# A change to a kernel

A Trainium2 kernel in raw Bass. Each change is traced through the code before it is run; then its result is given, and at the end why.

## The inputs

From the reference program:

~~~python
D_MODEL = 2048
BATCH = 1
SEQ = 256
DEPTH = 2
GRID_W = 64
N_MIXERS = 2
HEAD_DIM = 128
A_HEADS = 16
A_KV_HEADS = 4
ROPE_THETA = 10000.0
A_Q_BLOCK = 128
A_QKV_WIDTH = (A_HEADS + 2 * A_KV_HEADS) * HEAD_DIM
B_GROUPS = ((128, 1), (512, 4), (2048, 16))
B_HEADS_PER_GROUP = 8
B_Q_BLOCK = 64
B_WIDTH = len(B_GROUPS) * B_HEADS_PER_GROUP * HEAD_DIM
B_QKV_WIDTH = 3 * B_WIDTH
REL_BUCKETS = 32
REL_MAX_DISTANCE = 1024
D_FF = 5632
CONV_WIDTH = 3
EPS = 1e-6
NEG_INF = -1e30
N_A_LAYERS = (DEPTH + 1) // 2
N_B_LAYERS = DEPTH // 2
N_MIXERS_2 = 4
GROUP_WIDTH = D_MODEL // N_MIXERS_2
MIX_WIDTH = N_MIXERS_2 * GROUP_WIDTH
N_HEADS = GROUP_WIDTH // HEAD_DIM
Q_BLOCK = 128
RMS_EPS = 1e-6
NEG_INF_2 = -1e30
CMP_LEN = 32
CMP_STRIDE = 16
CMP_HIDDEN = HEAD_DIM
SEL_LEN = 64
SEL_TOPN = 16
WINDOW = 512
FORCED_BONUS = 1e6
MLA_Q_RANK = 384
MLA_KV_RANK = 128
MLA_NOPE = 128
MLA_ROPE = 64
MLA_V = 128
IN_WIDTH = sum(width for _, width in IN_SPLITS)
_drawn_inputs = setup_inputs
def setup_inputs(seed=0):
    out = dict(first_inputs(seed))
    for name, value in second_inputs(seed + 1).items():
        if name != "x":
            out[name + "_2"] = value
    return out
def setup_inputs(seed=0):
    import zlib
    import numpy as np
    out = dict(_drawn_inputs(seed))
    spreads = {}
    factors = {'a_q_gain': 8.0,
     'a_k_gain': 8.0,
     'mix_norm': 6.259,
     'conv_b': 3.063,
     'post_norm_g_2': 2.674,
     'nsa_cmp_pos_k_2': 55.004,
     'nsa_cmp_pos_v_2': 7.559,
     'mla_q_norm_g_2': 8.0,
     'mla_kv_norm_g_2': 8.0}
    for name, (base, spread) in spreads.items():
        noise = np.random.default_rng([zlib.crc32(name.encode()), seed]).standard_normal(out[name].shape)
        drawn = base * np.exp(spread * noise) if base else spread * noise
        out[name] = jnp.asarray(drawn.astype(out[name].dtype))
    for name, factor in factors.items():
        out[name] = (out[name] * factor).astype(out[name].dtype)
    return out
~~~

## The kernel

This version passes the check below. Parts that the changes do not touch are left out, as marked.

~~~python
from contextlib import ExitStack
import concourse.bass as bass
import numpy as np
from concourse import mybir
F32 = mybir.dt.float32
F32R = mybir.dt.float32r
ALU = mybir.AluOpType
ACT = mybir.ActivationFunctionType
AX_X = mybir.AxisListType.X
P = 128
TB = 2
S = TB * P
# ... lines 13 to 118 left out
    c.psum = ctx.enter_context(nc.psum_tensor("bank", [P, 8, 512], F32))
    c.bank = [c.psum[:, i, :] for i in range(8)]
# ... lines 121 to 187 left out
def three(pe, out, lh, ll, rh, rl, start, stop, skip=False):
    pe.matmul(out, lh, rh, start=start, stop=False, skip_group_check=skip)
    pe.matmul(out, lh, rl, start=False, stop=False, skip_group_check=skip)
    return pe.matmul(out, ll, rh, start=False, stop=stop, skip_group_check=skip)
def wide_high(c, pe, u, banks, k0):
    pe.wait_ge(c.w_high, u + 1)
    wh = split_view(c, u)[0]
    for i in range(2):
        for k in range(8):
            pe.matmul(banks[:, i, :], wh[:, k, i * P:(i + 1) * P], c.h[:, k0 + k, :, :].rearrange("p a n -> p (a n)"),
                      start=k0 + k == 0, stop=False, skip_group_check=True)
def wide_low(c, pe, u, banks, k0):
    pe.wait_ge(c.w_low, u + 1)
    wl = split_view(c, u)[1]
    for i in range(2):
        for k in range(8):
            ins = pe.matmul(banks[:, i, 0:S], wl[:, k, i * P:(i + 1) * P], c.hh[:, k0 + k, :],
                            start=False, stop=k0 + k == KT - 1, skip_group_check=True)
# ... lines 206 to 213 left out
def stage(c, keep=False):
    st = ExitStack()
    c.stages += 1
    tag = f"st{c.stages}_"
    def sb(name, shape, dt=F32):
        return st.enter_context(c.nc.sbuf_tensor(tag + name, shape, dt))
    before, c.sems = c.sems, ExitStack()
# ... lines 221 to 240 left out
class Boundary:
# ... lines 242 to 312 left out
    def idle_products(self, pe, n):
        c = self.c
        pe.wait_ge(c.o_squared, 8 * self.leaves() + 4)
        for _ in range(n):
            pe.matmul(self.bank(1, 0), c.hh[:, 0, 0:P], c.h[:, 1, :, :].rearrange("p a n -> p (a n)"), start=True, stop=True,
                      skip_group_check=True)
# ... lines 319 to 414 left out
        after, ahead = self.sums(dve, 0), self.sums(dve, 1)
# ... lines 416 to 445 left out
    def enter_pe(self, pe, s):
        if self.kind == "post":
            if s == 0:
                self.idle_products(pe, 13)
# ... lines 450 to 568 left out
        c, bank = self.c, self.c.bank[7]
# ... lines 570 to 589 left out
        c, bank = self.c, self.c.bank[7]
# ... lines 591 to 618 left out
    return act.activation(dst, src, ACT.Copy, scale=factor)
class Side:
    def __init__(self, wait=0, lag=2):
        self.wait, self.lag = wait, lag
        self.before, self.scalar, self.vector, self.jobs = None, {}, {}, {}
def qkv_product(c, consts, n_groups, per_group, take, loads, make_side):
# ... lines 625 to 628 left out
    with st:
# ... lines 630 to 632 left out
        first_in, first_high, first_low, eps_set = (sem(x) for x in ("first_in", "first_high", "first_low", "eps_set"))
# ... lines 634 to 636 left out
        side = make_side(sb, sem, taken, bound)
        own, turned, cleared = (sem(x) for x in ("own", "turned", "cleared"))
        jobs = [(g, job) for g in range(n_groups) for job in side.jobs.get(g, ())]
        first_late = n_groups - (1 if side.lag < per_group else 2)
        assert all(len(side.jobs.get(g, ())) <= 4 for g in range(first_late))
        left = {}
        block = st.enter_context(c.nc.Block())
        def group_before(j):
            g, rest = divmod(j - side.lag, per_group)
            return g - 1 if rest == 0 else -1
        def take_group(dve, g):
            dve.wait_ge(c.w_used, u0 + (g + 1) * per_group)
            bound.await_root(dve)
            for t in range(TB):
                take(dve, g, c.bank[4 + 2 * (g % 2) + t], t, bound).then_inc(taken, 1)
        @block.sync
        def _(sp):
            x = c.w["x"][0].rearrange("(t p) d -> p t d", p=P)
            def load_group(g):
                sp.dma_start(c.x[:, :, g * 512:(g + 1) * 512], x[:, :, g * 512:(g + 1) * 512]).then_inc(c.x_loaded[g], 16)
            sp.dma_start(c.ident[:, :], consts["ident"]).then_inc(g_loaded, 16)
            sp.dma_start(gain_rows[:, :], c.w["mix_norm"].rearrange("l (k p) -> (l k) p", p=P)).then_inc(g_loaded, 16)
            load_group(0)
            for i in range(2):
                sp.dma_start(first_raw[:, 2 * i:2 * i + 2, :], c.units[0][:, 2 * i:2 * i + 2, :]).then_inc(
                    c.arrived[0] if i else first_in, 16)
            for g in range(1, 4):
                load_group(g)
                load_unit(c, sp, g)
            load_unit(c, sp, 4)
            preload(c, sp, loads)
            for j in range(n):
                load_unit(c, sp, u0 + j + RAW)
        @block.scalar
        def _(act):
            def side_work(g):
                if g in side.scalar:
                    side.scalar[g](act)
            def take_jobs(group):
                for i, (g, job) in enumerate(jobs):
                    if g == group:
                        act.wait_ge(turned, i + 1)
                        take_job(act, job, c.bank[i % 4]).then_inc(cleared, 1)
            for name, at in (("ffn_norm", GAIN_FFN), ("pre_norm_g_2", GAIN_PRE)):
                act.dma_start(late_rows[at - GAIN_FFN:at - GAIN_FFN + 2 * KT, :],
                              c.w[name].rearrange("l (k p) -> (l k) p", p=P)).then_inc(late_loaded, 16)
            act.dma_start(late_rows[GAIN_END - GAIN_FFN:GAIN_END - GAIN_FFN + KT, :],
                          c.w["final_norm"].rearrange("(k p) -> k p", p=P)).then_inc(late_loaded, 16)
            act.wait_ge(eps_set, 1)
            act.activation(c.stat[:, 5, 0:1], c.eps[:, 0:1], ACT.Copy)
            act.wait_ge(g_taken, 1)
            for i in range(2):
                bound.high(act, 0, i)
                act.wait_ge(c.arrived[0] if i else first_in, 16)
                act.activation(c.high[0][:, halves[i]], c.raw[0][:, halves[i]], ACT.Copy).then_inc(c.w_high if i else first_high, 1)
            bound.high(act, 1)
            split_high(c, act, u0 + 1)
            bound.high(act, 2)
            for j in range(n):
                if j < n - 1:
                    split_high(c, act, u0 + j + AHEAD)
                if j == 0:
                    bound.high(act, 3)
                if j in (1, 2):
                    bound.square(act, 2 * j - 2)
                    bound.square(act, 2 * j - 1)
                if j == 3:
                    bound.root(act)
                if j % per_group == 0:
                    side_work(j // per_group - 1)
                take_jobs(group_before(j))
            side_work(n_groups - 1)
            for g in range(first_late, n_groups):
                take_jobs(g)
        @block.vector
        def _(dve):
            chain = Chain(dve, own)
            def side_work(g, i):
                if g in side.vector and 0 <= i < len(side.vector[g]):
                    if i == 0:
# ... lines 717 to 722 stand in the diff
            dve.wait_ge(g_taken, 1)
            for i in range(2):
                bound.low(dve, 0, i)
                dve.wait_ge(c.w_high if i else first_high, 1)
                dve.tensor_tensor(c.low[0][:, halves[i]], c.raw[0][:, halves[i]], c.high[0][:, halves[i]].bitcast(F32),
                                  ALU.subtract).then_inc(c.w_low if i else first_low, 1)
            bound.low(dve, 1)
            split_low(c, dve, u0 + 1)
            bound.low(dve, 2)
            for j in range(n):
                if j == 1:
                    bound.low(dve, 3)
                if j == 3:
                    dve.wait_ge(late_turned, 1)
                    dve.tensor_copy(c.gain[:, GAIN_FFN:], c.bank[2][:, 0:5 * KT]).then_inc(late_taken, 1)
                    dve.wait_ge(late_taken, 1)
                    first = c.gain[:, GAIN_PRE:GAIN_PRE + KT]
                    dve.tensor_tensor(first, first, c.gain[:, GAIN_END:GAIN_END + KT], ALU.mult)
                if j < n - 1:
                    split_low(c, dve, u0 + j + AHEAD)
                if j == 2:
                    bound.stats(dve)
                    side.before(chain)
                side_work(j // per_group - 1, j % per_group - side.wait)
                if j % per_group == per_group - 1:
                    take_group(dve, j // per_group)
            for i in range(len(side.vector.get(n_groups - 1, ()))):
                side_work(n_groups - 1, i)
            left[n_groups - 1] = chain.n
        @block.tensor
        def _(pe):
            def transposes(group):
                for i, (g, job) in enumerate(jobs):
                    if g == group:
                        pe.wait_ge(taken, 2 * (g + 1))
                        if left[g]:
                            pe.wait_ge(own, left[g])
# ... lines 760 to 768 stand in the diff
                for k in range(2):
                    kt = 4 * (u - u0) + k0 + k
                    for t in range(TB):
                        ins = three(pe, c.bank[4 + t][:, :], c.hh[:, kt, t * P:(t + 1) * P], c.hl[:, kt, t * P:(t + 1) * P],
                                    wh[:, k0 + k, :], wl[:, k0 + k, :], kt == 0, False)
                return ins
            pe.wait_ge(first_low, 1)
            first_products(u0, 0)
            pe.wait_ge(g_taken, 1)
            bound.turn(pe, 2)
            pe.wait_ge(c.w_low, 1)
            first_products(u0, 2).then_inc(c.w_used, 1)
            pe.wait_ge(c.w_low, 2)
            bound.await_chunks(pe, 4)
            first_products(u0 + 1, 0)
            bound.turn(pe, 3)
            first_products(u0 + 1, 2).then_inc(c.w_used, 1)
            for g in range(n_groups):
                if g >= 2:
                    pe.wait_ge(taken, 2 * (g - 1))
                if g == 1:
                    pe.wait_ge(late_taken, 1)
                for q in range(0 if g else 2, per_group):
                    u = u0 + g * per_group + q
                    if g == 0 and q == 3:
                        pe.wait_ge(late_loaded, 48)
                        pe.transpose(c.bank[2][:, 0:5 * KT], late_rows[:, :], c.ident[0:5 * KT, 0:5 * KT]).then_inc(late_turned, 1)
                    transposes(group_before(g * per_group + q))
                    pe.wait_ge(c.w_low, u + 1)
                    if g == 0:
                        bound.await_chunks(pe, 4 * q)
                    wh, wl = split_view(c, u)
                    for t in range(TB):
                        out = c.bank[4 + 2 * (g % 2) + t][:, :]
                        for k in range(4):
                            kt = 4 * q + k
                            ins = three(pe, out, c.hh[:, kt, t * P:(t + 1) * P], c.hl[:, kt, t * P:(t + 1) * P],
                                        wh[:, k, :], wl[:, k, :], kt == 0, kt == KT - 1)
                    ins.then_inc(c.w_used, 1)
            for g in range(first_late, n_groups):
                transposes(g)
    c.u0 += n
def out_product(c, per_group, bound=None):
    st, sb, sem = stage(c)
    u0 = c.u0
    n = 4 * per_group
    if bound:
        bound.unit = [u0 + (g + 1) * per_group - 1 for g in range(4)]
    with st:
        block = st.enter_context(c.nc.Block())
        def group_before(j, lag):
            g, rest = divmod(j - lag, per_group)
            return g - 1 if rest == 0 and g >= 1 else None
        @block.sync
        def _(sp):
            load_steps(c, sp, n)
        @block.scalar
        def _(act):
            split_high(c, act, u0 + 1)
            for j in range(n):
                if bound and group_before(j, 1) is not None:
                    bound.high(act, group_before(j, 1))
                if bound and group_before(j, 2) is not None:
                    bound.square(act, group_before(j, 2))
                if j < n - 1:
                    split_high(c, act, u0 + j + AHEAD)
        @block.vector
        def _(dve):
            def take(g):
                dve.wait_ge(c.w_used, u0 + (g + 1) * per_group)
                for t in range(TB):
                    cols = c.x[:, t, g * 512:(g + 1) * 512]
                    dve.tensor_tensor(cols, c.bank[SUM_BANK[g] + t], cols, ALU.add)
            split_low(c, dve, u0 + 1)
            for j in range(n):
                g = group_before(j, 0)
                if g is not None:
                    if bound:
                        bound.take(dve, g)
                    else:
# ... lines 849 to 856 left out
        def _(pe):
# ... lines 858 to 873 left out
def ffn(c, layer, enter, leave, scratch=None):
    st, sb, sem = stage(c)
    with st:
# ... lines 877 to 897 left out
        u0, _, slabs, _ = parts[-1]
# ... lines 899 to 901 left out
        def _(sp):
            for u0, s0, slabs, _ in parts:
# ... lines 904 to 906 left out
        def _(act):
# ... lines 908 to 960 left out
        def _(dve):
# ... lines 962 to 1029 left out
        def _(pe):
# ... lines 1031 to 1067 left out
def turn_stage(c, jobs):
    st, sb, sem = stage(c)
    with st:
# ... lines 1071 to 1073 left out
        def _(pe):
# ... lines 1075 to 1079 left out
        def _(act):
# ... lines 1081 to 1085 left out
def attention(c, units, joint=False, make_tables=None):
# ... lines 1087 to 1091 left out
    with st:
# ... lines 1093 to 1104 left out
        if tables:
            @block.sync
            def _(sp):
# ... lines 1108 to 1116 left out
        def _(pe):
# ... lines 1118 to 1165 left out
        def _(dve):
# ... lines 1167 to 1240 left out
        def _(act):
# ... lines 1242 to 1364 left out
class MixerB:
# ... lines 1366 to 1374 left out
    def run(self, enter, leave):
# ... lines 1376 to 1378 left out
        st, _, sem = stage(c)
        with st:
# ... lines 1381 to 1388 left out
            def _(sp):
                self.sync(sp)
            @block.scalar
            def _(act):
                self.scalar(act)
            @block.vector
            def _(dve):
                self.vector(dve)
            @block.tensor
            def _(pe):
# ... lines 1399 to 1615 left out
        bank, slot = 4 + 2 * (m % 2), self.slot(m)
# ... lines 1617 to 1684 left out
        before = self.out_step(s - 1)
# ... lines 1686 to 1711 left out
class Hybrid:
# ... lines 1713 to 1825 left out
    def run(self, ends, out):
# ... lines 1827 to 1830 left out
        st, _, sem = stage(c, keep=True)
# ... lines 1832 to 1837 left out
        with st:
# ... lines 1839 to 1846 left out
            def _(sp):
# ... lines 1848 to 1856 left out
            def _(act):
# ... lines 1858 to 1862 left out
            def _(dve):
# ... lines 1864 to 1870 left out
            def _(pe):
# ... lines 1872 to 1992 left out
    def pe_heads(self, pe, s):
# ... lines 1994 to 2010 left out
        for it in self.heads:
            b = it.n % 2
            if it.value_at == s:
# ... lines 2014 to 2019 left out
                if it.kind == "cmp":
                    ins = pe.matmul(half, it.value(0), self.prob_t[0:N_CMP, b, 0:S], start=it.first, stop=it.last,
                                    skip_group_check=True)
                else:
                    pe.matmul(half, it.value(0), self.prob_t[:, b, 0:S], start=it.first, stop=False,
                              skip_group_check=True)
                    ins = pe.matmul(half[:, P:S], it.value(1), self.prob_t[:, b, 2 * P:3 * P], start=False,
                                    stop=it.last, skip_group_check=True)
# ... lines 2028 to 2056 left out
    def pe_jobs(self, pe, s):
        c, bank = self.c, self.c.bank[3]
# ... lines 2059 to 2125 left out
        if s == F0 + 10:
            begin(17)
            pe.wait_ge(self.rotated, 5)
            pe.matmul(bank[0:H2, 0:S], self.f[:, 2, 1, :], self.strict[:, P:3 * P], start=True, stop=False,
                      skip_group_check=True)
            pe.matmul(bank[0:H2, 0:P], self.f[:, 2, 0, :], self.strict[:, 0:P], start=False, stop=True,
                      skip_group_check=True).then_inc(self.jobs, 1)
# ... lines 2133 to 2154 left out
        bank = 4 + 2 * (n % 2)
# ... lines 2156 to 2172 left out
        c, bank = self.c, self.c.bank[3]
# ... lines 2174 to 2303 left out
        bank = 4 + 2 * (n % 2)
# ... lines 2305 to 2400 left out
        c, bank = self.c, self.c.bank[3]
# ... lines 2402 to 2471 left out
def scoped(c, outer, tag):
    def sb(name, shape, dt=F32):
        return outer.enter_context(c.nc.sbuf_tensor(f"{tag}_{name}", shape, dt))
# ... lines 2475 to 2570 left out
~~~

## The check

Each version is built for the chip and then run in the instruction-level simulator with its race detector on. The run must end, and the outputs must be finite and agree with the reference within bounds. A version can fail by a data race, a semaphore race, a deadlock, NaN or inf, wrong values, a read of memory that it has not written, or a refusal by the build. The simulator fills memory that was never written with NaN and refuses most reads of bytes that still belong to an earlier tile.

## Change 1, to the kernel above

~~~diff
--- before.py
+++ after.py
@@ -717,6 +717,7 @@
                         dve.wait_ge(taken, 2 * (g + 1))
                     side.vector[g][i](chain)
                 left[g] = chain.n
+            dve.memset(c.h[:, 0, :, :].bitcast(F32).rearrange("p a n -> p (a n)"), 0.0)
             dve.memset(c.eps[:, :], EPS).then_inc(eps_set, 1)
             dve.wait_ge(g_turned, 1)
             dve.tensor_copy(c.gain[:, 0:2 * KT], c.bank[6][:, 0:2 * KT]).then_inc(g_taken, 1)
@@ -760,9 +761,17 @@
                         if i >= 4:
                             pe.wait_ge(cleared, i - 3)
                         transpose_job(c, pe, job, c.bank[i % 4]).then_inc(turned, 1)
+            def idle_products(n):
+                for _ in range(n):
+                    pe.matmul(c.bank[7][:, :], c.h[:, 0, 0, 0:P], c.h[:, 0, :, :].rearrange("p a n -> p (a n)"), start=True, stop=True,
+                              skip_group_check=True)
+            pe.wait_ge(eps_set, 1)
+            idle_products(4)
             pe.wait_ge(g_loaded, 32)
             pe.transpose(c.bank[6][:, 0:2 * KT], gain_rows[:, :], c.ident[0:2 * KT, 0:2 * KT]).then_inc(g_turned, 1)
+            idle_products(6)
             bound.turn(pe, 0)
+            idle_products(9)
             bound.turn(pe, 1)
             def first_products(u, k0):
                 wh, wl = split_view(c, u)
~~~

### Trace

1. Hunk 1 adds, on the vector queue just before the `eps_set` memset, a memset to 0.0 of `c.h[:, 0, :, :]`, seen as F32 and flattened. Hunk 2 adds, on the tensor queue, a helper writing `c.bank[7]` with stationary `c.h[:, 0, 0, 0:P]` and moving `c.h[:, 0, :, :]`. It adds `pe.wait_ge(eps_set, 1)` and four calls' worth before the gain transpose, six before `bound.turn(pe, 0)`, and nine between `bound.turn(pe, 0)` and `bound.turn(pe, 1)`.

2. What are the shapes? `wide_high` streams `c.h[:, k0 + k, :, :].rearrange("p a n -> p (a n)")` into a bank slice `banks[:, i, :]` of 512 columns, and `wide_low` uses `c.hh[:, k0 + k, :]` with S = 256 columns. So `c.h[:, k]` holds 2 x 256 values, apparently the high part then the low part, with `c.hh` and `c.hl` as its two halves. The definitions are left out. The new product is K=128, M=128, N=512 fp32, exactly 2 KiB, one bank. Both operands start at partition 0 in SBUF and share one dtype, so the shape is legal. The F32 bitcast of the memset output covers the same bytes; `.bitcast(F32)` already occurs on `c.high`.

3. Are the first four products fed with written data? Vector order is memset of `c.h`, then memset of `c.eps` with `.then_inc(eps_set, 1)`. The increment sits on the instruction after the producer, but the vector queue is strict FIFO with a drain between operations, so the zeros precede it. NaN from unwritten memory is closed. `eps_set` goes 0 to 1 once; scalar and tensor both wait for 1, so no semaphore race arises there.

4. Can the new wait deadlock? Before `eps_set`, the vector queue has only the two memsets. The tensor queue then waits `g_loaded` 32, fed by two sync DMAs of 16 each. Vector waits `g_turned`, incremented by the gain transpose after the four products, which wait for nothing else. No cycle.

5. Bank 7: the first product group writes `c.bank[4 + t]`, banks 4 and 5; the gain transpose uses bank 6. Group 1 writes banks 6 and 7 with its own start flag at kt == 0, later on the same in-order tensor queue. Old contents cannot leak into a sum. Whether the boundary's `turn` uses bank 7 is in left-out lines, and stays open.

6. Who writes `c.h[:, 0]` afterwards? First products read `c.hh[:, kt, ...]` and `c.hl[:, kt, ...]` with kt = 4 * 0 + 0 + 0 = 0, so real data must be there before `first_products(u0, 0)`. The writers are `bound.high(act, 0, i)` and `bound.low(dve, 0, i)`, with i = 0 covering the first part of chunk 0, hence tile 0.

7. Are the first ten products ordered ahead of those writers? Scalar starts `high(0, 0)` after `g_taken` and after chunk 0 is transposed. The transposes of `bound.turn(pe, 0)` follow all ten on the tensor queue, and MATMULs start and complete in program order, as the Trainium skill's tensor engine page states. Whatever signal `turn(pe, 0)` gives thus covers the ten.

8. Are the nine products after `turn(pe, 0)` ordered ahead as well? They are issued after the chunk 0 transposes. Scalar runs `act.wait_ge(g_taken, 1)`, then `bound.high(act, 0, 0)`, which needs chunk 0 only; chunk 1 is taken by the separate `bound.high(act, 1)` later. `g_taken` descends from the gain transpose, before the nine. None of the nine carries a semaphore increment, and the next increment able to cover them is in `bound.turn(pe, 1)`.

9. In machine terms: the last chunk 0 transpose raises the boundary's count; scalar writes tile 0 of `c.hh` while tensor streams `c.h[:, 0, :, :]`, 512 fp32 columns nine times. Vector's `bound.low(dve, 0, 0)` then writes tile 0 of `c.hl`, also within the moving operand. Reads by tensor and writes by scalar and vector share bytes with no wait between. The discarded product in bank 7 keeps values unharmed, yet the access pair is unordered.

10. Could `high` wait for chunk 1? Its body is left out. The split of chunk 0 into halves, waiting on `first_in` for half a unit, is made for an early start, which speaks against it.

11. Ranking: no build fault, hang or NaN shows; wrong values are unlikely. The forecast is a data race on `c.h[:, 0]` between the nine later idle products and `bound.high(act, 0, 0)`, followed by `bound.low(dve, 0, 0)`. The residual doubt lies in the unseen boundary waits.

Verdict before the run: it fails with a data race (chance of passing: 10 in 100).

### Result

The version failed with a data race.

~~~text
RaceCondition: Single-core race (core 0)
WRITE(h) without proper synchronization with prior op READ(h) which is PE instruction #28, but this WRITE is only synchronized with PE instructions through #19.
Prior Instruction I-624 :  PE Matmult out=[dt.float32@bank_set+3584:[[4096, 128], [1, 512]]] in=[dt.float32r@h_set:[[8192, 128], [1, 512]], dt.float32r@h_set:[[8192, 128], [1, 128]]] start_tensor_calc=True stop_tensor_calc=True tile_size=(128, 128) tile_position=(0, 0) 
Current Instruction I-131 : ACT Activation wait:S[x_turned]>=1 out=[dt.float32r@h_set:[[8192, 128], [1, 256]]] in=[dt.float32@bank_set:[[4096, 128], [1, 256]], 0, dt.float32@gain_set:[[112, 128], [1, 1]], 0] func=ActivationFunctionType.Copy 
~~~

## Trying a fix

Steps 8 and 9 found it: the ACT write of `h` waits for `x_turned` 1, which covers PE through #19, while the ninth late product, #28, still reads tile 0. The idle operand must be a tile written only after all nineteen products; chunk 3's `KT - 1` serves.

~~~diff
--- before.py
+++ after.py
@@ -718,5 +718,5 @@
                     side.vector[g][i](chain)
                 left[g] = chain.n
-            dve.memset(c.h[:, 0, :, :].bitcast(F32).rearrange("p a n -> p (a n)"), 0.0)
+            dve.memset(c.h[:, KT - 1, :, :].bitcast(F32).rearrange("p a n -> p (a n)"), 0.0)
             dve.memset(c.eps[:, :], EPS).then_inc(eps_set, 1)
             dve.wait_ge(g_turned, 1)
@@ -764,5 +764,5 @@
             def idle_products(n):
                 for _ in range(n):
-                    pe.matmul(c.bank[7][:, :], c.h[:, 0, 0, 0:P], c.h[:, 0, :, :].rearrange("p a n -> p (a n)"), start=True, stop=True,
+                    pe.matmul(c.bank[7][:, :], c.h[:, KT - 1, 0, 0:P], c.h[:, KT - 1, :, :].rearrange("p a n -> p (a n)"), start=True, stop=True,
                               skip_group_check=True)
             pe.wait_ge(eps_set, 1)
~~~

Tile `KT - 1` belongs to chunk 3, whose writers likely wait for `bound.turn(pe, 3)`, queued behind every idle product. The memset moves with the reads, so they still find zeros after `eps_set`. No count or space changes. The remaining risk is a left-out line of the boundary that uses bank 7 or writes the last tile early, which seems small. Chance of passing: 90 in 100.

The patched version passed the check.

The run confirms that products on tile `KT - 1` no longer meet a writer that the checker finds unordered; the patched version was not run on a chip. The patch cures the fault, adds no wait and keeps all nineteen products. The try's "must be" is too strict: tile 0 could stay the operand if its writers waited for an increment raised after the ninth late product. That chunk 3's writers wait for `bound.turn(pe, 3)` rests on left-out lines. The zeroing memset still carries no increment of its own; the increment on the `eps` memset, later compute on the same vector queue, covers it.

## Why change 1 failed

The checker's message gives the rule: a write must be synchronized with the earlier read. A wait covers the PE work up to the increment that it counts, and nothing issued after it. Before the change no printed PE line read `c.h[:, 0]` between `bound.turn(pe, 0)` and the writes of chunk 0; `first_products(u0, 0)` reads it only after `first_low`.

On a chip the printed code shows no harm from this pair: the product is never used, the group that later takes bank 7 begins at `kt == 0`, and the scalar write lands whatever PE reads. The chip case was not run.

The trace in hindsight. The forecast was right. Steps 8 and 9 decided it: the nine products follow `turn(pe, 0)`, and the scalar write needs only chunk 0. Step 7 is borne out by "through #19", which by a likely count of eight transposes covers the first ten. Step 3 names more than it needs in "strict FIFO with a drain between operations, so the zeros precede it": strict FIFO and an increment that fires at completion carry it, the drain does not. The Trainium skill's VectorE page says that the drain is no data-visibility fence. The patched version has the same memset order, so the checker accepts it; a chip is not settled. Steps 6 and 10 rested on left-out bodies and a guess about the halves; `wait:S[x_turned]>=1`, with PE covered only through #19, settles step 10, and the write of 256 columns at the start of `h` bears out step 6 for the scalar engine. Step 5's doubt about bank 7 in `turn` raises no fault in the patched version, which writes the same bank. The vector pair of step 9 is not in the message.

To carry over. When dummy matmuls are added between hand-offs, find for each the later writes to its operand buffer, from every engine that writes it, and check that each is ordered, by its own wait or through a chain of waits, behind an increment that the matmul itself or a later matmul, transpose or drain on its queue raises.
